# A change to a kernel

A Trainium2 kernel in Tile for eight cores. Each change is traced through the code before it is run; then its result is given, and at the end why.

## The inputs

From the reference program:

~~~python
D_MODEL = 1024
BATCH = 1
SEQ = 1024
DEPTH = 2
N_MIXERS = 4
DN_ALPHA = (2.0 * DEPTH) ** 0.25
DN_BETA = (8.0 * DEPTH) ** -0.25
LN_EPS = 1e-5
GDN_HEADS = 8
GDN_DK = D_MODEL // GDN_HEADS
GDN_DV = D_MODEL // GDN_HEADS
GDN_CONV = 4
GDN_CHUNK = 64
RET_HEADS = 4
RET_DK = D_MODEL // RET_HEADS
RET_DV = 2 * D_MODEL // RET_HEADS
RET_CHUNK = 128
RET_ROPE_BASE = 10000.0
GMLP_CHUNK = 128
GMLP_WIDTH = 2 * D_MODEL
GMLP_GROUPS = 8
SB_HEADS = 16
SB_DH = D_MODEL // SB_HEADS
SB_BLOCK = 128
FFN_HIDDEN = ((8 * D_MODEL // 3 + 255) // 256) * 256
FFN_CONV = 3
kernel_name = 'hybrid_interleaved_gdn_ret_gmlp_sb_trunk'
F32 = jnp.float32
~~~

The reference program's inputs, by name, type and shape, before any split over the cores:

~~~text
x: bfloat16 [1, 1024, 1024]
c: bfloat16 [1, 1024]
cond_w: bfloat16 [1024, 1024]
cond_b: bfloat16 [1024]
ada_w: bfloat16 [2, 1024, 6144]
ada_b: bfloat16 [2, 6144]
ln_g: bfloat16 [2, 2, 1024]
ln_b: bfloat16 [2, 2, 1024]
ffn_up: bfloat16 [2, 1024, 5632]
ffn_conv_w: bfloat16 [2, 3, 2816]
ffn_conv_b: bfloat16 [2, 2816]
ffn_down: bfloat16 [2, 2816, 1024]
gdn_w_in: bfloat16 [1024, 4112]
gdn_conv_w: bfloat16 [4, 3072]
gdn_a_log: bfloat16 [8]
gdn_dt_bias: bfloat16 [8]
gdn_norm_w: bfloat16 [128]
gdn_w_out: bfloat16 [1024, 1024]
ret_w_in: bfloat16 [1024, 6144]
ret_w_out: bfloat16 [2048, 1024]
gmlp_w_in: bfloat16 [1024, 4096]
gmlp_ln_g: bfloat16 [2048]
gmlp_ln_b: bfloat16 [2048]
gmlp_w_s: bfloat16 [8, 128, 128]
gmlp_b_s: bfloat16 [8, 128]
gmlp_w_out: bfloat16 [2048, 1024]
sb_w_in: bfloat16 [1024, 3072]
sb_w_out: bfloat16 [1024, 1024]
~~~

## The kernel

This version passes the check below. Parts that the changes do not touch are left out, as marked.

~~~python
import math
from contextlib import ExitStack
import ml_dtypes
import numpy as np
import concourse.bass as bass
from concourse import mybir
BF = mybir.dt.bfloat16
F32 = mybir.dt.float32
AF = mybir.ActivationFunctionType
OP = mybir.AluOpType
AX = mybir.AxisListType
GROUPS = [list(range(8))]
# ... lines 13 to 32 left out
def _lvmasks():
# ... lines 34 to 36 left out
    for lv in range(1, 7):
        s = 1 << lv
        out.append(-1.0 * (((i // s) % 2 == 1) & (i // (2 * s) == c // s)))
    return np.stack(out, 1)
def _rope():
    pos = np.arange(1024, dtype=np.float64)
    inv = 10000.0 ** (-np.linspace(0.0, 1.0, 128))
    ang = inv[:, None] * pos[None, :]
    c, s = np.cos(ang), np.sin(ang)
    tabs = []
    for h in range(4):
        lg = math.log(1.0 - 2.0 ** (-5.0 - h))
        up = np.exp(lg * pos)[None, :]
        dn = np.exp(-lg * pos)[None, :] / 16.0
        tabs.append(np.stack([c * up, s * up, c * dn, s * dn], 1))
# ... lines 52 to 58 stand in the diff
    identd = nc.inline_tensor(_bf(np.eye(128)), name="kident")
    maskd = nc.inline_tensor(_bf(_masks()), name="kmasks")
    lvd = nc.inline_tensor(_bf(_lvmasks()), name="klv")
    roped = nc.inline_tensor(_bf(_rope()), name="krope")
    def after(dma, trig):
        tc.add_manual_dep(
            dma.ins,
            trig.ins.name,
            mybir.DependencyInfo(mybir.DependencyClass.Sync, mybir.DependencyReason.DATA),
            reason="load behind the send",
        )
    tab_state = {"fence": None, "used": []}
    def nosync(a, b):
        tc.add_manual_dep(
            a.ins,
            b.ins.name,
            mybir.DependencyInfo(mybir.DependencyClass.NoSync, mybir.DependencyReason.DATA),
            reason="activation table order",
        )
    def act_set(name):
        f = S.preload_act_table_set(name)
        for u in tab_state["used"]:
            nosync(f, u)
        tab_state["fence"], tab_state["used"] = f, []
    def ACT(*a, **k):
        r = S.activation(*a, **k)
        if tab_state["fence"] is not None:
# ... lines 86 to 91 stand in the diff
            cc.wait_inc(cc.sems[0], inc, acquire=[dst])
        return cc.last_trigger
    def gather(dst, src, pat):
        return coll(dst, src, pat, "repeat")
    def a2a(dst, src, pat):
        return coll(dst, src, pat, "rearrange")
    with ExitStack() as st:
        pool = st.enter_context(tc.sbuf_pool(name="persist", bufs=1))
        wbig = st.enter_context(tc.sbuf_pool(name="wbig", bufs=4))
        pp = st.enter_context(tc.psum_pool(name="ps", bufs=5))
        def ps(name, dt=F32, n=512, tag="b"):
            return pp.tile([128, n], dt, name=name, tag=tag, bufs={"b": 5, "L": 2, "st": 1}[tag])
        warm = pool.tile([1, 2], F32, name="warm")
        V.memset(warm[:], 1.0)
        act_set("silu_and_others")
# ... lines 107 to 110 left out
        ident_t = pool.tile([128, 128], BF, name="ident")
        ident = ident_t[:]
# ... lines 113 to 136 left out
        P.memset(half[:], -0.5)
        P.memset(phalf[:], 0.5)
        P.memset(vf[:], 0.0)
# ... lines 140 to 144 left out
        wu = pool.tile([128, 8, 2, 352], BF, name="wu", tag="wu", bufs=1)
        pend = []
        def later(out_ap, in_ap):
            pend.append((out_ap, in_ap))
        def feed(trig, n):
            for o, i in pend[:n]:
                after(nc.sync.dma_start(out=o, in_=i), trig)
            del pend[:n]
        def load_w16(src_ap, name):
            t = wbig.tile([128, 8, 1024], BF, name=name, tag="w")
            for c in range(4):
                later(t[0:src_ap.shape[0], 2 * c:2 * c + 2, :], src_ap[:, 2 * c:2 * c + 2, :])
            return t
        def load_wu(l):
            t = wu if l == 0 else pool.tile([128, 8, 2, 352], BF, name="wu", tag="wu", bufs=1)
            upw = ins["ffn_up"][l].rearrange("(k p) n -> p k n", p=128)
            for kk in range(2):
                for g in range(2):
                    later(t[:, kk * 4:kk * 4 + 4, g, :], upw[:, kk * 4:kk * 4 + 4, bass.ds(pid * 352 + g * 2816, 352)])
            return t
        def load_wd(l, t):
            dn = ins["ffn_down"][l].rearrange("(r c) n -> c r n", r=8)
            return load_w16(dn[t * 128:t * 128 + (128 if t < 2 else 96)], f"wd{l}{t}")
        def rhs_(h, k):
            return hT[h][:, :, k, :]
        def tok_(n, k):
            return hG[n // 4][:, k, (n % 4) * 128:(n % 4) * 128 + 128]
        def bc(a):
            return a.unsqueeze(2).to_broadcast([128, 8, 128])
        with tc.sbuf_pool(name="gdn", bufs=1) as gp:
            def small(name):
                return gp.tile([128, 8], F32, name=name)
            ada = ins["ada_w"]
            win = ins["gdn_w_in"].rearrange("(k p) n -> p k n", p=128)
            xin = ins["x"][0].rearrange("(n p) f -> p n f", p=128)
# ... lines 180 to 183 left out
            cw = gp.tile([128, 8, 128], BF, name="cw", tag="sq")
# ... lines 185 to 191 left out
            nc.sync.dma_start(out=crow[:], in_=ins["c"][:, :])
            nc.sync.dma_start(out=cw[:], in_=ins["cond_w"].rearrange("(k p) n -> p k n", p=128))
            nc.sync.dma_start(out=adt[0], in_=ada[0, :, 0:2048])
            nc.scalar.dma_start(out=cb[:], in_=ins["cond_b"][:].unsqueeze(1))
            nc.scalar.dma_start(out=ident, in_=identd[:, :])
            for n in range(2):
                nc.sync.dma_start(out=xt[:, 2 * n:2 * n + 2, :], in_=xin[:, 2 * n:2 * n + 2, :])
            nc.scalar.dma_start(out=va[:], in_=ins["ada_b"].rearrange("l (k p) -> (l k) p", p=128))
            nc.scalar.dma_start(out=wabf[:], in_=win[:, :, 4096:4112].rearrange("p k (t h) -> p k t h", t=2))
            for g in range(3):
                nc.scalar.dma_start(out=vg[g * 4:g * 4 + 4, :], in_=ins["gdn_conv_w"][:, bass.ds(pida * 128 + g * 1024, 128)])
            nc.scalar.dma_start(out=alog[:, 0:1], in_=ins["gdn_a_log"][:].partition_broadcast(128))
            nc.scalar.dma_start(out=alog[:, 1:2], in_=ins["gdn_dt_bias"][:].partition_broadcast(128))
# ... lines 205 to 215 left out
            ACT(eb[:], pe2[:, 0:1], AF.Silu, bias=cbf[:])
            act_set("natural_log_exp_and_others")
            part = gp.tile([128, 96], F32, name="part")
            rec = gp.tile([128, 8, 96], F32, name="rec")
            def matvecs(q, pm, v0):
                for m in range(16):
                    v = v0 + m
# ... lines 223 to 225 left out
            V.tensor_copy(part[:, 0:16], pm[:, 0:16])
            trig0 = gather(rec[:, :, 0:16], part[:, 0:16], "R p f -> S p R f")
# ... lines 228 to 242 left out
            ld(nw[:], ins["gdn_norm_w"][:].partition_broadcast(128))
            xres = gp.tile([128, 1024], BF, name="xres")
            for h in range(2):
                ld(xres[h * 64:h * 64 + 64, :], ins["x"][0][bass.ds(pid * 64 + h * 512, 64), :])
            ld(vb[0:32, :], ins["ln_g"].rearrange("l i (k p) -> (l i k) p", p=128))
            ld(vb[32:64, :], ins["ln_b"].rearrange("l i (k p) -> (l i k) p", p=128))
            ld(vf[0:6, :], ins["ffn_conv_w"].rearrange("l j c -> (l j) c"))
            ld(vf[6:8, :], ins["ffn_conv_b"][:, :])
            wgo = load_w16(ins["gdn_w_out"].rearrange("(k p) n -> p k n", p=128), "wgo")
            load_wu(0)
            feed(trig0, 8)
            pv = ps("pv", BF)
            T.transpose(pv[:, 0:96], va[:], ident[0:96, 0:96])
            V.tensor_copy(vac[:], pv[:, 0:96])
            def x_tr(hf, kp):
                px = ps("px", BF, 1024)
                for k2 in range(2):
                    k = kp * 2 + k2
                    for n in range(4):
                        T.transpose(px[:, k2 * 512 + n * 128:k2 * 512 + n * 128 + 128], xt[:, hf * 4 + n, k * 128:(k + 1) * 128], ident)
                return px
            def x_ev(hf, kp, px):
                k = kp * 2
                V.tensor_scalar(hG[hf][:, k, :], px[:, 0:512], affA[:, 0, k:k + 1], mod[:, k:k + 1], OP.mult, OP.add)
                S.activation(hG[hf][:, k + 1, :], px[:, 512:1024], AF.Identity, scale=affA[:, 0, k + 1:k + 2], bias=mod[:, k + 1:k + 2])
# ... lines 268 to 272 left out
            ACT(nea[:], alog[:, 0:1], AF.Exp)
            V.tensor_reduce(mod[:, 0:16], rec[:, :, 0:16].rearrange("p r f -> p f r"), AX.X, OP.add)
# ... lines 275 to 278 left out
            raws = {}
            qkv = {}
            def proj(g, hf, eng):
                if hf == 0:
                    raws[g] = gp.tile([128, 1028], BF, name="raw", tag="raw", bufs=2)
                    P.memset(raws[g][:, 0:3], 0.0)
# ... lines 285 to 288 left out
                eng(raws[g][:, 3 + hf * 512:515 + hf * 512], pr[:])
            diag = gp.tile([128, 12, 128], BF, name="diag")
            def conv(g, hf):
                pc = ps("pc")
                for j in range(4):
                    T.matmul(pc[:], lhsT=diag[:, g * 4 + j, :], rhs=raws[g][:, hf * 512 + j:hf * 512 + j + 512], start=(j == 0), stop=(j == 3))
                th = gp.tile([128, 512], F32, name="th", tag="th", bufs=2)
                ACT(th[:], pc[:], AF.Tanh)
                V.scalar_tensor_tensor(qkv[g][:, hf * 512:hf * 512 + 512], th[:], 1.0, pc[:], OP.add, OP.mult)
            ab = gp.tile([128, 8, 2], F32, name="ab")
            pab = ps("pab", tag="L")
# ... lines 300 to 386 left out
            for t in range(3):
                w = 128 if t < 2 else 96
                T.transpose(pv3[0:w, 128 + t * 16:144 + t * 16], vf[:, t * 128:t * 128 + w], ident[0:16, 0:16])
# ... lines 390 to 393 left out
            P.tensor_scalar(nwh[:], nw[:], 0.5, 1.0, OP.mult, OP.mult)
# ... lines 395 to 400 left out
            xaT = [pool.tile([128, 8, 64], BF, name="xaT", tag=f"xaT{h}", bufs=2) for h in range(2)]
            def f_k():
                pk = ps("pk", BF, 1024)
                for n in range(8):
                    T.transpose(pk[:, n * 128:(n + 1) * 128], kT[:, n * 128:(n + 1) * 128], ident)
                kt = gp.tile([128, 8, 128], BF, name="kt", tag="kt")
                S.copy(kt[:], pk[:].rearrange("p (n d) -> p n d", n=8))
                P.tensor_mul(kxbv[:, :, 0:128], kt[:], bc(egc[:]))
                P.tensor_mul(kp_[:], kt[:], bc(ekd[:]))
            def f_v():
                pk = ps("pvt", BF, 1024)
                for n in range(8):
                    T.transpose(pk[:, n * 128:(n + 1) * 128], qkv[2][:, n * 128:(n + 1) * 128], ident)
                V.tensor_mul(kxbv[:, :, 128:256], pk[:].rearrange("p (n d) -> p n d", n=8), bc(nk[:]))
            def f_z(h2):
# ... lines 416 to 419 left out
                thz = gp.tile([128, 256], F32, name="thz", tag="thz", bufs=2)
                ACT(thz[:], pz[:, 0:256], AF.Tanh, scale=0.5)
                z2 = zs[:, 2 * h2:2 * h2 + 2, :]
                V.scalar_tensor_tensor(z2, thz[:].rearrange("p (n d) -> p n d", n=2), 1.0, pz[:, 0:256].rearrange("p (n d) -> p n d", n=2), OP.add, OP.mult)
                P.tensor_mul(z2, z2, nwh[:].unsqueeze(1).to_broadcast([128, 2, 128]))
            def f_q1():
                qT = qkv[0]
                sq = gp.tile([128, 1024], BF, name="sq", tag="sq", bufs=1)
                P.tensor_mul(sq[:], qT[:], qT[:])
# ... lines 429 to 434 left out
                return sq
            def f_q2(sq):
                pq = ps("pq")
                for n in range(8):
                    T.matmul(pq[:, n:n + 1], lhsT=sq[:, n * 128:(n + 1) * 128], rhs=onesb[:, 0:1], start=True, stop=True)
                V.tensor_scalar(ssqq[:], pq[:, 0:8], 1e-6, 1.28e-4, OP.add, OP.mult)
            def f_x():
                pk = ps("pxr", BF, 1024)
                for k in range(8):
                    T.transpose(pk[:, k * 128:(k + 1) * 128], xres[:, k * 128:(k + 1) * 128], ident)
                for h in range(2):
                    S.copy(xaT[h][:], pk[:].rearrange("p (n h d) -> p n h d", n=8, h=2)[:, :, h, :])
            hold = {}
            def mv(q):
                if q == 1:
                    hold["pm"] = ps("pm2", tag="L")
                matvecs(q, hold["pm"], (q - 1) * 16)
            def mv_send():
                V.tensor_copy(part[:, 16:96], hold["pm"][:, 0:80])
                gather(rec[:, :, 16:96], part[:, 16:96], "R p f -> S p R f")
            fill = [
# ... lines 456 to 461 left out
                lambda: hold.update(sq=f_q1()),
                lambda: (f_z(0), f_z(1)),
                lambda: f_q2(hold["sq"]),
# ... lines 465 to 469 left out
            ib = ident.unsqueeze(1).to_broadcast([128, 4, 128])
            for hf in range(2):
                am = gp.tile([128, 4, 128], BF, name="am", tag="am", bufs=2)
                V.tensor_mul(am[:], AT[:, hf * 4:hf * 4 + 4, :], msk[:, 2, :].unsqueeze(1).to_broadcast([128, 4, 128]))
# ... lines 474 to 476 left out
                for n in range(4):
                    T.transpose(pt0[:, n * 128:(n + 1) * 128], am[:, n, :], ident)
                V.tensor_sub(tt[:].rearrange("p (n d) -> p n d", n=4), ib, am[:])
                V.tensor_sub(tm[:].rearrange("p (n d) -> p n d", n=4), ib, pt0[:, 0:512].rearrange("p (n d) -> p n d", n=4))
                Tm.append(tm)
                TT.append(tt)
            for lv in range(1, 7):
                s = 1 << lv
                def sel(t, b, n=None, s=s):
                    v = t if n is None else t[:, n * 128:(n + 1) * 128]
                    return v.rearrange("p (m two s) -> p m two s", two=2, s=s)[:, :, b, :]
                us = []
                for hf in range(2):
                    U = gp.tile([128, 512], BF, name="U", tag="U", bufs=6)
                    P.memset(U[:], 0.0)
                    us.append(U)
                for hf in range(2):
# ... lines 494 to 496 left out
                    V.tensor_mul(
                        us[hf][:].rearrange("p (n m two s) -> p n m two s", n=4, two=2, s=s)[:, :, :, 0, :],
                        pu[:, 0:256].rearrange("p (n m s) -> p n m s", n=4, s=s),
                        lvm[:, lv - 1, :].rearrange("p (m s) -> p m s", s=s).unsqueeze(1).to_broadcast([128, 4, 64 // s, s]),
                    )
                for hf in range(2):
# ... lines 503 to 511 left out
                    for n in range(4):
                        T.matmul(pt2[:, n * 64:(n + 1) * 64], lhsT=U[:, n * 128:(n + 1) * 128], rhs=sel(TT[hf][:], 1, n), start=True, stop=False)
                        T.matmul(pt2[:, n * 64:(n + 1) * 64], lhsT=ident, rhs=sel(TT[hf][:], 1, n), start=False, stop=True)
                    S.copy(sel(TT[hf][:], 1), pt2[:, 0:256].rearrange("p (m s) -> p m s", s=s))
# ... lines 516 to 518 left out
            for h2 in range(4):
# ... lines 520 to 522 left out
                for n in (2 * h2, 2 * h2 + 1):
# ... lines 524 to 526 left out
                    else:
                        S.mul(wv[:, n, :], pws, sn[:, n:n + 1])
            for hf in range(2):
# ... lines 530 to 532 left out
                S.copy(XT[:, hf * 4:hf * 4 + 4, :], px2[:].rearrange("p (n d) -> p n d", n=4))
# ... lines 534 to 539 left out
            ga = [gp.tile([128, 8, 64], BF, name=f"ga{h}") for h in range(2)]
# ... lines 541 to 543 left out
            def chain(n, Sf):
                pc_ = ps("pC", tag="L")[:, 0:128]
# ... lines 546 to 549 left out
                Sf2 = gp.tile([128, 128], F32, name="Sf", tag="Sf", bufs=2)
# ... lines 551 to 553 left out
                else:
                    V.scalar_tensor_tensor(Sb[:], Sf[:], egl[:, n:n + 1], pc_, OP.mult, OP.add)
                    V.scalar_tensor_tensor(Sf2[:], Sf[:], egl[:, n:n + 1], pc_, OP.mult, OP.add)
                Sbs.append(Sb)
                return Sf2
            def post(h):
# ... lines 560 to 566 left out
                sqo = gp.tile([128, 512], F32, name="sqo", tag="th", bufs=2)
                S.activation(sqo[:], po[:], AF.Square)
                V.tensor_reduce(ssq[:, b:b + 4], sqo[:].rearrange("p (n d) -> p n d", n=4), AX.X, OP.add)
                V.scalar_tensor_tensor(rms[:, b:b + 4], ssq[:, b:b + 4], 1.0 / 128, ssqq[:, b:b + 4], OP.mult, OP.add)
                ACT(rms[:, b:b + 4], rms[:, b:b + 4], AF.Ln)
                ACT(rms[:, b:b + 4], rms[:, b:b + 4], AF.Exp, scale=-0.5)
                pg2 = ps("pg2", BF, 1024)
                for m in range(b, b + 4):
                    cm = slice((m % 4) * 128, (m % 4) * 128 + 128)
                    V.scalar_tensor_tensor(oss[:, m, :], po[:, cm], rms[:, m:m + 1], zs[:, m, :], OP.mult, OP.mult)
                    T.transpose(pg2[:, cm], oss[:, m, :], ident)
                S.copy(go[h][:].rearrange("p s t -> p (s t)"), pg2[:, 0:512])
                a2a(ga[h][:], go[h][:], "R p S f -> S p R f")
# ... lines 580 to 585 left out
            act_set("natural_log_exp_and_others")
# ... lines 587 to 590 left out
            V.tensor_reduce(mod[:, 16:96], rec[:, :, 16:96].rearrange("p r f -> p f r"), AX.X, OP.add)
            V.tensor_add(mod[:, 16:96], mod[:, 16:96], vac[:, 16:96])
            for i in range(4):
                c0 = (16, 40, 64, 88)[i]
                V.tensor_scalar_add(gcolT[:, i, :], mod[:, c0:c0 + 8], 1.0)
            for stg, (lnrow, shc) in {1: (0, 24), 2: (1, 48), 3: (2, 72)}.items():
                gcol = vcol[:, lnrow * 8:lnrow * 8 + 8]
                bcol = vcol[:, 32 + lnrow * 8:32 + lnrow * 8 + 8]
                sc = gp.tile([128, 8], F32, name="sc1p", tag="sc1p", bufs=2)
                V.tensor_scalar_add(sc[:], mod[:, shc + 8:shc + 16], 1.0)
                V.tensor_mul(affA[:, stg, :], gcol, sc[:])
                V.tensor_mul(affB[:, stg, :], bcol, sc[:])
                V.tensor_add(affB[:, stg, :], affB[:, stg, :], mod[:, shc:shc + 8])
            V.tensor_copy(lnG[:], vcol[:, 0:32])
# ... lines 605 to 644 stand in the diff
                        k += 1
                        S.activation(mine[:, k, :], xn[:, k, :], AF.Identity, scale=affA[:, stage, k:k + 1], bias=affB[:, stage, k:k + 1])
                        incs.append(cc.remote_dma_broadcast_einops(
                            hT[h][:, :, ks, :].rearrange("p r k t -> p r (k t)"), mine[:, ks, :].rearrange("p k t -> p (k t)"), remote_sem=cc.sems[q], repeat="R p f -> S p R f"))
                    for q in range(4):
                        cc.wait_inc(cc.sems[q], incs[q], acquire=[hT[h][:, :, 2 * q:2 * q + 2, :]])
                V.tensor_mul(xr[:], xn[:], lnG[:, gi * 8:gi * 8 + 8].unsqueeze(2).to_broadcast([128, 8, 64]))
# ... lines 652 to 671 stand in the diff
            if h == 0:
                V.tensor_copy(tails[t][0:w, :], gr[0:w, 512:514])
            cw_ = fcol[0:w, t, l * 3:l * 3 + 3]
            cvb = fcol[0:w, t, 6 + l:7 + l]
            cc_ = fp.tile([128, 512], BF, name="cc", tag="cc", bufs=3)
            sg = fp.tile([128, 512], BF, name="sg", tag="sg", bufs=3)
            act = fp.tile([128, 8, 64], BF, name="act", tag="act", bufs=3)
            V.tensor_scalar(cc_[0:w, :], gr[0:w, 2:514], cw_[:, 2:3], cvb, OP.mult, OP.add)
            V.scalar_tensor_tensor(cc_[0:w, :], gr[0:w, 1:513], cw_[:, 1:2], cc_[0:w, :], OP.mult, OP.add)
# ... lines 681 to 707 stand in the diff
                    later(wvg[:, :, g, :], wr[:, :, bass.ds(pid * 256 + 2048 + g * 2048, 256)])
# ... lines 709 to 781 stand in the diff
                            V.tensor_mul(stl[:, 0:128], pst[:, 0:128], msk[:, 0, :])
                            if w > 128:
                                S.copy(stl[:, 128:w], pst[:, 128:w])
# ... lines 785 to 808 stand in the diff
                    V.tensor_sub(var[:], p4[:, 1], var[:])
                    ACT(rst[:], var[:], AF.Ln, bias=epst[:, 1:2])
                    ACT(rst[:], rst[:], AF.Exp, scale=-0.5)
                    xh = rp_.tile([128, 16, 64], BF, name=f"xh{h}")
                    for u in range(4):
                        cs = slice(4 * u, 4 * u + 4)
                        V.tensor_sub(xh[:, cs], ro[:, cs], p4[:, 0, u].unsqueeze(1).to_broadcast([128, 4, 64]))
# ... lines 816 to 853 stand in the diff
                            else:
                                S.activation(yT[:, k, :], yT[:, k, :], AF.Identity, scale=vcol[:, 24 + k:25 + k], bias=vcol[:, 56 + k:57 + k])
                            T.transpose(pt[0:64, k * 128:(k + 1) * 128], yT[:, k, :], ident)
                        sl = slice(q * 512, q * 512 + 512)
                        (S.copy if q else V.tensor_copy)(yo[:, sl], pt[0:64, sl])
                        incs.append(cc.remote_dma_broadcast_einops(ev[:, :, sl], yo[:, sl], remote_sem=cc.sems[q], repeat="R p f -> S p R f"))
                    for q in range(2):
                        cc.wait_inc(cc.sems[q], incs[q], acquire=[ev[:, :, q * 512:q * 512 + 512]])
# ... lines 862 to 864 stand in the diff
~~~

## The check

Each version is built for the chip and then run in the instruction-level simulator with its race detector on. The run must end, and the outputs must be finite and agree with the reference within bounds. A version can fail by a data race, a semaphore race, a deadlock, NaN or inf, wrong values, a read of memory that it has not written, or a refusal by the build. The simulator fills memory that was never written with NaN and refuses most reads of bytes that still belong to an earlier tile. Tile gives a tile its slot at its first write; tiles of one tag take their slots in the order in which the code first writes them, while other ready work may be reordered; a deadlock over slots is found when the kernel is built.

## Change 1, to the kernel above

~~~diff
--- before.py
+++ after.py
@@ -52,7 +52,7 @@
     return np.stack(tabs, 0)
 def kernel(tc, ins, outs):
     nc = tc.nc
-    V, S, P, T = nc.vector, nc.scalar, nc.gpsimd, nc.tensor
+    V, S, P = nc.vector, nc.scalar, nc.gpsimd
     pid = nc.sync.partition_id()
     pidv = nc.vector.partition_id()
     out = outs[0]
@@ -86,6 +86,19 @@
             nosync(r, tab_state["fence"])
         tab_state["used"].append(r)
         return r
+    pe_state = {"on": False, "last": None}
+    class Ordered:
+        def _do(self, r):
+            if pe_state["on"]:
+                if pe_state["last"] is not None:
+                    nosync(r, pe_state["last"])
+                pe_state["last"] = r
+            return r
+        def matmul(self, *a, **k):
+            return self._do(nc.tensor.matmul(*a, **k))
+        def transpose(self, *a, **k):
+            return self._do(nc.tensor.transpose(*a, **k))
+    T = Ordered()
     def coll(dst, src, pat, kind):
         with tc.collective(replica_groups=GROUPS, shared_outs=[dst], sems=1) as cc:
             inc = cc.remote_dma_broadcast_einops(dst, src, remote_sem=cc.sems[0], **{kind: pat})
@@ -605,40 +618,50 @@
             V.tensor_copy(lnH[:], vcol[:, 32:64])
             wd = [load_wd(0, t) for t in range(3)]
             feed(trig0, 12)
-            def outproj(pairs):
-                py = ps("py", tag="L")
-                for i, (a, w) in enumerate(pairs):
+            def outproj(pairs, py=None, part=(0, 1)):
+                if py is None:
+                    py = ps("py", tag="L")
+                a0, a1 = (len(pairs) * part[0]) , (len(pairs) * part[1])
+                for i in range(int(round(a0)), int(round(a1))):
+                    a, w = pairs[i]
                     for c in range(8):
                         T.matmul(py[:, c * 64:(c + 1) * 64], lhsT=w[:, c * 128:(c + 1) * 128], rhs=a, start=(i == 0 and c == 0), stop=(i == len(pairs) - 1 and c == 7))
-                return py[:].rearrange("p (c t) -> p c t", c=8)
-            def ln_norm(py, h, gi, name):
+                return py
+            def ln_a(py, h, gi):
+                py = py[:].rearrange("p (c t) -> p c t", c=8)
                 tsq = pool.tile([128, 8, 2, 64], BF, name="tsq", tag="tsq", bufs=2)
                 yg = pool.tile([128, 8, 64], F32, name="yg", tag="yg", bufs=1)
-                pst = ps("pst", tag="st")
                 for c4 in range(2):
                     cs = slice(c4 * 4, c4 * 4 + 4)
                     V.tensor_mul(yg[:, cs], py[:, cs], gcolT[:, gi, cs].unsqueeze(2).to_broadcast([128, 4, 64]))
                     V.scalar_tensor_tensor(tsq[:, cs, 0, :], xaT[h][:, cs], ALPHA, yg[:, cs], OP.mult, OP.add)
                     S.activation(tsq[:, cs, 1, :], tsq[:, cs, 0, :], AF.Square)
+                return tsq
+            def ln_b(tsq):
+                pst = ps("pst", tag="st")
                 for c in range(8):
                     T.matmul(pst[:, 0:128], lhsT=meanw[:], rhs=tsq[:, c], start=(c == 0), stop=(c == 7))
+                return pst
+            def ln_rstd(pst):
                 var = pool.tile([128, 64], F32, name="var", tag="var", bufs=2)
                 rst = pool.tile([128, 64], F32, name="rst", tag="rst", bufs=2)
                 S.activation(var[:], pst[:, 0:64], AF.Square)
                 V.tensor_sub(var[:], pst[:, 64:128], var[:])
                 ACT(rst[:], var[:], AF.Ln, bias=epst[:, 0:1])
                 ACT(rst[:], rst[:], AF.Exp, scale=-0.5)
-                return tsq, pst[:, 0:64], rst
-            def ln_half(py, h, gi, stage):
+                return pst[:, 0:64], rst
+            def ln_c(tsq, pst, h, gi, stage):
                 xn = pool.tile([128, 8, 64], BF, name="xn", tag="xn", bufs=2)
                 mine = pool.tile([128, 8, 64], BF, name="mine", tag="mine", bufs=2)
                 xr = pool.tile([128, 8, 64], BF, name="xaT", tag=f"xaT{h}", bufs=2)
                 with tc.collective(replica_groups=GROUPS, shared_outs=[hflat[h][:]], sems=4) as cc:
-                    tsq, mean, rst = ln_norm(py, h, gi, stage)
+                    mean, rst = ln_rstd(pst)
                     incs = []
+                    for u in range(2):
+                        cs = slice(4 * u, 4 * u + 4)
+                        V.tensor_sub(xn[:, cs], tsq[:, cs, 0, :], mean.unsqueeze(1).to_broadcast([128, 4, 64]))
                     for q in range(4):
                         ks = slice(2 * q, 2 * q + 2)
-                        V.tensor_sub(xn[:, ks], tsq[:, ks, 0, :], mean.unsqueeze(1).to_broadcast([128, 2, 64]))
                         V.tensor_mul(xn[:, ks], xn[:, ks], rst[:].unsqueeze(1).to_broadcast([128, 2, 64]))
                         k = 2 * q
                         V.tensor_scalar(mine[:, k, :], xn[:, k, :], affA[:, stage, k:k + 1], affB[:, stage, k:k + 1], OP.mult, OP.add)
@@ -652,20 +675,27 @@
                 V.tensor_add(xr[:], xr[:], lnH[:, gi * 8:gi * 8 + 8].unsqueeze(2).to_broadcast([128, 8, 64]))
                 xaT[h] = xr
                 return cc.last_trigger
-            py = outproj([(ga[0][:, k, :], wgo[:, k, :]) for k in range(8)])
-            trig = ln_half(py, 0, 0, 1)
-            py = outproj([(ga[1][:, k, :], wgo[:, k, :]) for k in range(8)])
-            trig = ln_half(py, 1, 0, 1)
-        def ffn_up(l, fp, wu, h, t, rcs, tails, cc):
+            pe_state["on"] = True
+            py0 = outproj([(ga[0][:, k, :], wgo[:, k, :]) for k in range(8)])
+            tsq0 = ln_a(py0, 0, 0)
+            pst = ln_b(tsq0)
+            trig = ln_c(tsq0, pst, 0, 0, 1)
+            py1 = outproj([(ga[1][:, k, :], wgo[:, k, :]) for k in range(8)])
+            tsq1 = ln_a(py1, 1, 0)
+        def ffn_mm(wu, h, t, ks=range(8), pgu=None):
             w = 128 if t < 2 else 96
-            pgu = [ps("pf") for g in range(2)]
-            for k in range(8):
+            if pgu is None:
+                pgu = [ps("pf") for g in range(2)]
+            for k in ks:
                 for g in range(2):
                     T.matmul(pgu[g][0:w, :], lhsT=wu[:, k, g, t * 128:t * 128 + w], rhs=rhs_(h, k), start=(k == 0), stop=(k == 7))
+            return pgu
+        def ffn_act(l, fp, pgu, h, t, tails):
+            w = 128 if t < 2 else 96
             gr = fp.tile([128, 514], BF, name="gr", tag="gr", bufs=3)
             if h == 0:
                 V.memset(gr[:, 0:2], 0.0)
-                tails[t] = fp.tile([128, 2], BF, name=f"tail{t}")
+                tails[t] = fp.tile([128, 2], BF, name=f"tail{t}", tag=f"tail{t}", bufs=1)
             else:
                 V.tensor_copy(gr[0:w, 0:2], tails[t][0:w, :])
             S.copy(gr[0:w, 2:514], pgu[0][0:w, :])
@@ -681,27 +711,26 @@
             V.scalar_tensor_tensor(cc_[0:w, :], gr[0:w, 0:512], cw_[:, 0:1], cc_[0:w, :], OP.mult, OP.add)
             ACT(sg[0:w, :], cc_[0:w, :], AF.Silu)
             V.tensor_mul(act[0:w].rearrange("p s t -> p (s t)"), pgu[1][0:w, :], sg[0:w, :])
-            i = 3 * h + t
+            return act
+        def ffn_rc(fp):
+            return {(h, t): fp.tile([128, 8, 64], BF, name=f"rc{h}{t}", tag=f"rc{h}{t}", bufs=1) for h in range(2) for t in range(3)}
+        def ffn_coll(rcs, which):
+            return tc.collective(replica_groups=GROUPS, shared_outs=[rcs[h, t][0:128 if t < 2 else 96] for h, t in which], sems=len(which))
+        def ffn_send(cc, i, rcs, act, h, t):
+            w = 128 if t < 2 else 96
             incs = cc.remote_dma_broadcast_einops(rcs[h, t][0:w], act[0:w], remote_sem=cc.sems[i], rearrange="R p S f -> S p R f")
             cc.wait_inc(cc.sems[i], incs, acquire=[rcs[h, t][0:w]])
             return cc.last_trigger
-        def ffn_both(l, fp, wu, feeds):
-            rcs = {(h, t): fp.tile([128, 8, 64], BF, name=f"rc{h}{t}") for h in range(2) for t in range(3)}
-            tails = {}
-            with tc.collective(replica_groups=GROUPS, shared_outs=[rcs[h, t][0:128 if t < 2 else 96] for h in range(2) for t in range(3)], sems=6) as cc:
-                for h in range(2):
-                    for t in range(3):
-                        feed(ffn_up(l, fp, wu, h, t, rcs, tails, cc), feeds[3 * h + t])
-            return rcs
         def ffn_pairs(h, rcs, wd):
             return [(rcs[h, t][0:w, r, :], wd[t][0:w, r, :]) for t, w in ((0, 128), (1, 128), (2, 96)) for r in range(8)]
         hp = pid // 2
+        fp = st.enter_context(tc.sbuf_pool(name="ffn", bufs=1, reuse_waits="tile"))
         with tc.sbuf_pool(name="retw", bufs=1, reuse_waits="tile") as rw:
             wr = ins["ret_w_in"].rearrange("(k p) n -> p k n", p=128)
             wqk = rw.tile([128, 8, 2, 256], BF, name="wqk")
             wvg = rw.tile([128, 8, 2, 256], BF, name="wvg")
             tab = rw.tile([128, 4, 1024], BF, name="tab")
-            with tc.sbuf_pool(name="ffn0", bufs=1, reuse_waits="tile") as fp:
+            if True:
                 for g in range(2):
                     later(wqk[:, :, g, :], wr[:, :, bass.ds(hp * 256 + g * 1024, 256)])
                 for g in range(2):
@@ -709,73 +738,88 @@
                 for g in range(2):
                     later(tab[:, 2 * g:2 * g + 2, :], roped[bass.ds(hp, 1)].rearrange("o p f t -> p (o f) t")[:, 2 * g:2 * g + 2, :])
                 wro = [load_w16(ins["ret_w_out"].rearrange("(k p) n -> p k n", p=128)[:, 0:8], "wro0")]
+                rcs = ffn_rc(fp)
+                tails = {}
+                pst = ln_b(tsq1)
+                trig = ln_c(tsq1, pst, 1, 0, 1)
                 act_set("silu_and_others")
-                rcs = ffn_both(0, fp, wu, (2, 2, 2, 2, 2, 0))
+                acts = {}
+                for t in range(3):
+                    pgu = ffn_mm(wu, 0, t)
+                    acts[0, t] = ffn_act(0, fp, pgu, 0, t, tails)
+                hts = [(0, 0), (0, 1), (0, 2), (1, 0), (1, 1), (1, 2)]
+                with ffn_coll(rcs, hts) as cc:
+                    for i, (h, t) in enumerate(hts):
+                        if h == 1:
+                            pgu = ffn_mm(wu, h, t)
+                            acts[h, t] = ffn_act(0, fp, pgu, h, t, tails)
+                        feed(ffn_send(cc, i, rcs, acts[h, t], h, t), (2, 2, 2, 2, 2, 0)[i])
                 act_set("natural_log_exp_and_others")
-                for h in range(2):
-                    py = outproj(ffn_pairs(h, rcs, wd))
-                    trig = ln_half(py, h, 1, 2)
-                act_set("silu_and_others")
+                py0 = outproj(ffn_pairs(0, rcs, wd))
+                tsq0 = ln_a(py0, 0, 1)
+                py1 = outproj(ffn_pairs(1, rcs, wd), None, (0, 2 / 3))
+                pst = ln_b(tsq0)
+                outproj(ffn_pairs(1, rcs, wd), py1, (2 / 3, 1))
+                trig = ln_c(tsq0, pst, 0, 1, 2)
+                tsq1 = ln_a(py1, 1, 1)
             with tc.sbuf_pool(name="ret", bufs=1, reuse_waits="tile") as rp_:
-                wro.append(load_w16(ins["ret_w_out"].rearrange("(k p) n -> p k n", p=128)[:, 8:16], "wro1"))
-                wu1 = load_wu(1)
-                wd = [load_wd(1, t) for t in range(2)]
-                feed(trig, 2)
                 rot = [[rp_.tile([128, 1024], BF, name=f"rot{g}{d}") for d in range(2)] for g in range(2)]
                 qr, kr = rot
                 vtk = rp_.tile([128, 8, 256], BF, name="vtk")
                 mo = [[rp_.tile([128, 8, 2, 64], BF, name=f"mo{h}{g}") for g in range(2)] for h in range(2)]
                 mr = [[rp_.tile([128, 8, 2, 64], BF, name=f"mr{h}{g}") for g in range(2)] for h in range(2)]
-                def ret_qk(h):
+                def ret_qk(h, g):
                     sl = slice(h * 512, h * 512 + 512)
-                    for g in range(2):
-                        raws = [rp_.tile([128, 512], BF, name=f"rr{d}", tag=f"rr{d}", bufs=2) for d in range(2)]
-                        pr2 = [ps("prq") for d in range(2)]
-                        for k in range(8):
-                            for d in range(2):
-                                T.matmul(pr2[d][:], lhsT=wqk[:, k, g, d * 128:d * 128 + 128], rhs=rhs_(h, k), start=(k == 0), stop=(k == 7))
+                    raws = [rp_.tile([128, 512], BF, name=f"rr{d}", tag=f"rr{d}", bufs=2) for d in range(2)]
+                    pr2 = [ps("prq") for d in range(2)]
+                    for k in range(8):
                         for d in range(2):
-                            ev_ = S.copy(raws[d][:], pr2[d][:])
-                        feed(ev_, 2)
-                        c_, s_ = tab[:, 2 * g, sl], tab[:, 2 * g + 1, sl]
-                        for d in range(2):
-                            o = rot[g][d][:, sl]
-                            tmp = rp_.tile([128, 512], BF, name="rtmp", tag="rtmp", bufs=2)
-                            V.tensor_mul(o, raws[0][:], s_ if d else c_)
-                            V.tensor_mul(tmp[:], raws[1][:], c_ if d else s_)
-                            (V.tensor_add if d else V.tensor_sub)(o, o, tmp[:])
-                def ret_v(h):
+                            T.matmul(pr2[d][:], lhsT=wqk[:, k, g, d * 128:d * 128 + 128], rhs=rhs_(h, k), start=(k == 0), stop=(k == 7))
                     for d in range(2):
-                        pv_ = ps("pv_")
-                        for k in range(8):
-                            T.matmul(pv_[:], lhsT=wvg[:, k, 0, d * 128:d * 128 + 128], rhs=rhs_(h, k), start=(k == 0), stop=(k == 7))
-                        vT = rp_.tile([128, 512], BF, name="vT", tag="vT", bufs=2)
-                        feed(S.copy(vT[:], pv_[:]), 1)
-                        pvt = ps("pvt", BF, 1024)
-                        for m in range(4):
-                            T.transpose(pvt[:, m * 128:(m + 1) * 128], vT[:, m * 128:(m + 1) * 128], ident)
-                        V.tensor_copy(vtk[:, 4 * h:4 * h + 4, d * 128:d * 128 + 128], pvt[:, 0:512].rearrange("p (n d) -> p n d", n=4))
-                def ret_g(h):
+                        ev_ = S.copy(raws[d][:], pr2[d][:])
+                    feed(ev_, 2)
+                    c_, s_ = tab[:, 2 * g, sl], tab[:, 2 * g + 1, sl]
                     for d in range(2):
-                        pg_ = ps("pg_")
-                        for k in range(8):
-                            T.matmul(pg_[:], lhsT=wvg[:, k, 1, d * 128:d * 128 + 128], rhs=rhs_(h, k), start=(k == 0), stop=(k == 7))
-                        ACT(mo[h][1][:, :, d, :], pg_[:].rearrange("p (s t) -> p s t", s=8), AF.Silu)
-                def ret_attn(h):
-                    with tc.collective(replica_groups=GROUPS, shared_outs=[mr[h][0][:], mr[h][1][:]], sems=2) as cc:
-                        ret_attn_body(h, cc)
+                        o = rot[g][d][:, sl]
+                        tmp = rp_.tile([128, 512], BF, name="rtmp", tag="rtmp", bufs=2)
+                        V.tensor_mul(o, raws[0][:], s_ if d else c_)
+                        V.tensor_mul(tmp[:], raws[1][:], c_ if d else s_)
+                        (V.tensor_add if d else V.tensor_sub)(o, o, tmp[:])
+                def ret_vp(h, d):
+                    pv_ = ps("pv_")
+                    for k in range(8):
+                        T.matmul(pv_[:], lhsT=wvg[:, k, 0, d * 128:d * 128 + 128], rhs=rhs_(h, k), start=(k == 0), stop=(k == 7))
+                    vT = rp_.tile([128, 512], BF, name="vT", tag="vT", bufs=2)
+                    feed(S.copy(vT[:], pv_[:]), 1)
+                    return vT
+                def ret_vt(h, d, vT):
+                    pvt = ps("pvt", BF, 1024)
+                    for m in range(4):
+                        T.transpose(pvt[:, m * 128:(m + 1) * 128], vT[:, m * 128:(m + 1) * 128], ident)
+                    V.tensor_copy(vtk[:, 4 * h:4 * h + 4, d * 128:d * 128 + 128], pvt[:, 0:512].rearrange("p (n d) -> p n d", n=4))
+                def ret_g(h, d):
+                    pg_ = ps("pg_")
+                    for k in range(8):
+                        T.matmul(pg_[:], lhsT=wvg[:, k, 1, d * 128:d * 128 + 128], rhs=rhs_(h, k), start=(k == 0), stop=(k == 7))
+                    e_ = rp_.tile([128, 512], F32, name="ge", tag="ge", bufs=2)
+                    ACT(e_[:], pg_[:], AF.Exp, scale=-1.0)
+                    V.tensor_scalar(e_[:], e_[:], 1e30, 1.0, OP.min, OP.add)
+                    ACT(e_[:], e_[:], AF.Ln)
+                    ACT(e_[:], e_[:], AF.Exp, scale=-1.0)
+                    V.tensor_mul(mo[h][1][:, :, d, :], e_[:].rearrange("p (s t) -> p s t", s=8), pg_[:].rearrange("p (s t) -> p s t", s=8))
+                def ret_coll(h):
+                    return tc.collective(replica_groups=GROUPS, shared_outs=[mr[h][0][:], mr[h][1][:]], sems=2)
                 def ret_send(h, g, cc):
                     inc = cc.remote_dma_broadcast_einops(mr[h][g][:].rearrange("p s d t -> p s (d t)"), mo[h][g][:].rearrange("p s d t -> p s (d t)"), remote_sem=cc.sems[g], rearrange="R p S f -> S p R f")
                     cc.wait_inc(cc.sems[g], inc, acquire=[mr[h][g][:]])
                     return cc.last_trigger
-                def ret_attn_body(h, cc):
-                    feed(ret_send(h, 1, cc), 1)
+                def ret_scores(h):
                     sts = []
                     for j in range(4 * h + 4):
                         i0 = max(j * 128, 512 * h)
                         w = 512 * (h + 1) - i0
                         stl = rp_.tile([128, w], BF, name=f"ST{h}{j}")
-                        pst = ps("pst")
+                        pst = ps("psc")
                         for d in range(2):
                             T.matmul(pst[:, 0:w], lhsT=kr[d][:, j * 128:(j + 1) * 128], rhs=qr[d][:, i0:i0 + w], start=(d == 0), stop=(d == 1))
                         if j >= 4 * h:
@@ -785,24 +829,31 @@
                         else:
                             (S.copy if j % 2 else V.tensor_copy)(stl[:], pst[:])
                         sts.append((stl, w))
+                    return sts
+                def ret_o(h, sts):
                     for d in range(2):
                         po = ps("pro")
                         for j, (stl, w) in enumerate(sts):
                             T.matmul(po[:, 512 - w:512], lhsT=vtk[:, j, d * 128:d * 128 + 128], rhs=stl[:], start=(j == 0), stop=(j == len(sts) - 1))
                         (V.tensor_copy if d else S.copy)(mo[h][0][:, :, d, :], po[:].rearrange("p (s t) -> p s t", s=8))
-                    feed(ret_send(h, 0, cc), 2)
-                def ret_std(h):
+                def std_sq(h):
                     ro = mr[h][0][:].rearrange("p s d t -> p (s d) t")
-                    rgt = mr[h][1][:].rearrange("p s d t -> p (s d) t")
                     sq = rp_.tile([128, 16, 64], BF, name=f"rsq{h}")
                     for u in range(2):
                         S.activation(sq[:, 8 * u:8 * u + 8], ro[:, 8 * u:8 * u + 8], AF.Square)
+                    return sq
+                def std_stat(h, sq):
+                    ro = mr[h][0][:].rearrange("p s d t -> p (s d) t")
                     pst = ps("pstr", tag="st")
                     p4 = pst[:].rearrange("p (a h t) -> p a h t", a=2, h=4)
                     for a, src in ((0, ro), (1, sq)):
                         for hd in range(4):
                             for c in range(4):
                                 T.matmul(p4[:, a, hd, :], lhsT=meanr[:], rhs=src[:, 4 * hd + c, :], start=(c == 0), stop=(c == 3))
+                    return p4
+                def std_fin(h, p4):
+                    ro = mr[h][0][:].rearrange("p s d t -> p (s d) t")
+                    rgt = mr[h][1][:].rearrange("p s d t -> p (s d) t")
                     var = rp_.tile([128, 4, 64], F32, name="rvar", tag="rvar", bufs=2)
                     rst = rp_.tile([128, 4, 64], F32, name="rrst", tag="rrst", bufs=2)
                     S.activation(var[:], p4[:, 0], AF.Square)
@@ -816,38 +867,87 @@
                         V.tensor_mul(xh[:, cs], xh[:, cs], rst[:, u].unsqueeze(1).to_broadcast([128, 4, 64]))
                         V.tensor_mul(xh[:, cs], xh[:, cs], rgt[:, cs])
                     return [(xh[:, k, :], wro[k // 8][:, k % 8, :]) for k in range(16)]
-                ret_qk(0)
-                ret_v(0)
-                ret_g(0)
-                ret_g(1)
-                act_set("natural_log_exp_and_others")
-                ret_attn(0)
-                py = outproj(ret_std(0))
-                ln_half(py, 0, 2, 3)
-                ret_qk(1)
-                ret_v(1)
-                ret_attn(1)
-                py = outproj(ret_std(1))
-                trig = ln_half(py, 1, 2, 3)
+                ret_qk(0, 0)
+                pst = ln_b(tsq1)
+                ret_qk(0, 1)
+                trig = ln_c(tsq1, pst, 1, 1, 2)
+                wro.append(load_w16(ins["ret_w_out"].rearrange("(k p) n -> p k n", p=128)[:, 8:16], "wro1"))
+                wu1 = load_wu(1)
+                wd = [load_wd(1, t) for t in range(2)]
+                feed(trig, 2)
+                v0 = ret_vp(0, 0)
+                v1 = ret_vp(0, 1)
+                ret_vt(0, 0, v0)
+                s0 = ret_scores(0)
+                ret_g(0, 0)
+                ret_vt(0, 1, v1)
+                ret_g(0, 1)
+                ret_o(0, s0)
+                with ret_coll(0) as cc:
+                    feed(ret_send(0, 1, cc), 1)
+                    feed(ret_send(0, 0, cc), 2)
+                ret_qk(1, 0)
+                ret_qk(1, 1)
+                sq0 = std_sq(0)
+                p4 = std_stat(0, sq0)
+                v0 = ret_vp(1, 0)
+                op0 = std_fin(0, p4)
+                v1 = ret_vp(1, 1)
+                ret_vt(1, 0, v0)
+                s1 = ret_scores(1)
+                ret_vt(1, 1, v1)
+                ret_o(1, s1)
+                py0 = outproj(op0)
+                tsq0 = ln_a(py0, 0, 2)
+                ret_g(1, 0)
+                pst = ln_b(tsq0)
+                ret_g(1, 1)
+                trig = ln_c(tsq0, pst, 0, 2, 3)
+                with ret_coll(1) as cc:
+                    feed(ret_send(1, 1, cc), 1)
+                    feed(ret_send(1, 0, cc), 2)
+                sq1 = std_sq(1)
+                p4 = std_stat(1, sq1)
+                op1 = std_fin(1, p4)
+                wd.append(load_wd(1, 2))
+                rcs = ffn_rc(fp)
+                tails = {}
+                acts = {}
+                pgu = ffn_mm(wu1, 0, 0)
+                act_first = pgu
+                py1 = outproj(op1)
+                tsq1 = ln_a(py1, 1, 2)
+                pgu1 = ffn_mm(wu1, 0, 1, range(4))
+                pst = ln_b(tsq1)
+                ffn_mm(wu1, 0, 1, range(4, 8), pgu1)
+                trig = ln_c(tsq1, pst, 1, 2, 3)
                 act_set("silu_and_others")
-        with tc.sbuf_pool(name="ffn1", bufs=1, reuse_waits="tile") as fp:
-            wd.append(load_wd(1, 2))
-            rcs = ffn_both(1, fp, wu1, (2, 2, 2, 2, 2, 9))
+                acts[0, 0] = ffn_act(1, fp, act_first, 0, 0, tails)
+                acts[0, 1] = ffn_act(1, fp, pgu1, 0, 1, tails)
+                pgu = ffn_mm(wu1, 0, 2)
+                acts[0, 2] = ffn_act(1, fp, pgu, 0, 2, tails)
+        with tc.sbuf_pool(name="fin", bufs=1, reuse_waits="tile") as lp:
+            with ffn_coll(rcs, hts) as cc:
+                for i, (h, t) in enumerate(hts):
+                    if h == 1:
+                        pgu = ffn_mm(wu1, h, t)
+                        acts[h, t] = ffn_act(1, fp, pgu, h, t, tails)
+                    feed(ffn_send(cc, i, rcs, acts[h, t], h, t), (2, 2, 2, 2, 2, 9)[i])
             act_set("natural_log_exp_and_others")
-            for h in range(2):
-                py = outproj(ffn_pairs(h, rcs, wd))
-                yT = fp.tile([128, 8, 64], BF, name=f"yT{h}")
-                yo = fp.tile([64, 1024], BF, name=f"yo{h}")
-                ev = fp.tile([64, 8, 1024], BF, name=f"ev{h}")
+            def fin(tsq, pst, h):
+                yT = lp.tile([128, 8, 64], BF, name=f"yT{h}")
+                yo = lp.tile([64, 1024], BF, name=f"yo{h}")
+                ev = lp.tile([64, 8, 1024], BF, name=f"ev{h}")
                 with tc.collective(replica_groups=GROUPS, shared_outs=[ev[:]], sems=2) as cc:
-                    tsq, mean, rst = ln_norm(py, h, 3, 4)
+                    mean, rst = ln_rstd(pst)
                     incs = []
                     pt = ps("ptf", BF, 1024)
+                    for u in range(2):
+                        cs = slice(4 * u, 4 * u + 4)
+                        V.tensor_sub(yT[:, cs], tsq[:, cs, 0, :], mean.unsqueeze(1).to_broadcast([128, 4, 64]))
                     for q in range(2):
-                        for q2 in range(2):
-                            ks = slice(4 * q + 2 * q2, 4 * q + 2 * q2 + 2)
-                            V.tensor_sub(yT[:, ks], tsq[:, ks, 0, :], mean.unsqueeze(1).to_broadcast([128, 2, 64]))
-                            V.tensor_mul(yT[:, ks], yT[:, ks], rst[:].unsqueeze(1).to_broadcast([128, 2, 64]))
+                        ks = slice(4 * q, 4 * q + 4)
+                        V.tensor_mul(yT[:, ks], yT[:, ks], rst[:].unsqueeze(1).to_broadcast([128, 4, 64]))
                         for k in range(4 * q, 4 * q + 4):
                             if k % 2 == 0:
                                 V.tensor_scalar(yT[:, k, :], yT[:, k, :], vcol[:, 24 + k:25 + k], vcol[:, 56 + k:57 + k], OP.mult, OP.add)
@@ -862,3 +962,12 @@
                 for q in range(2):
                     sl = slice(q * 512, q * 512 + 512)
                     nc.sync.dma_start(out=out[0][h * 512:h * 512 + 512].rearrange("(r p) f -> p r f", p=64)[:, :, sl], in_=ev[:, :, sl])
+            py0 = outproj(ffn_pairs(0, rcs, wd))
+            tsq0 = ln_a(py0, 0, 3)
+            py1 = outproj(ffn_pairs(1, rcs, wd), None, (0, 2 / 3))
+            pst = ln_b(tsq0)
+            outproj(ffn_pairs(1, rcs, wd), py1, (2 / 3, 1))
+            fin(tsq0, pst, 0)
+            tsq1 = ln_a(py1, 1, 3)
+            pst = ln_b(tsq1)
+            fin(tsq1, pst, 1)
~~~

### Trace

1. Hunks, in order.
 - `T` becomes `Ordered`; with `pe_state["on"]` each matmul and transpose gets a NoSync edge to the one before.
 - `outproj` can be split by `part`; `ln_norm`/`ln_half` become `ln_a`, `ln_b`, `ln_rstd`, `ln_c` (tags "L", "st", `tsq`, `yg`, `xn`, `mine`).
 - `ffn_up`/`ffn_both` become `ffn_mm`, `ffn_act`, `ffn_rc`, `ffn_coll`, `ffn_send`; `rc*` and `tail*` get tags with bufs=1.
 - Pool `ffn` is opened through `st`, before `retw`, and stays open.
 - The retention helpers are split; `ret_g` builds silu from Exp and Ln with a new F32 tile `ge`, bufs=2.
 - The retention schedule is interleaved with the layer norms; the final stage uses pool `fin`.

2. Can the PE chain close a cycle over PSUM slots? `nosync(r, pe_state["last"])` points from newer to older. "st" has one slot. The order is `ln_b(tsq1)`, `std_stat(0)`, `ln_b(tsq0)`, `std_stat(1)`, `ln_b(tsq1)`; between each pair stand the readers of the earlier tile (`ln_rstd` and the subtraction in `ln_c`, or `std_fin`). No reader of a "st" tile follows a later "st" write in the code, so the chain closes no cycle there.

3. Tag "b" has five slots. The worst stretch is `pgu = ffn_mm(wu1, 0, 0)` (two), then `pgu1` (two), both held over `ln_c`: four held. `py1` uses "L" and `pst` uses "st". The third `ffn_mm(wu1, 0, 2)` needs two slots; one is free, and `ffn_act(1, fp, act_first, ...)` before it releases two. That fits.

4. The split accumulation: `ffn_pairs` has 3×8 = 24 pairs. `part=(0, 2/3)` runs i = 0..15 and `(2/3, 1)` runs 16..23. `start` is only at i=0, c=0; `stop` only at i=23, c=7. Between the parts `ln_b` writes its own bank; by the PSUM page of the Trainium skill a first matmul clears the bits of its own bank only. The partial sum survives.

5. `act` with bufs=3: three `acts[0, t]` exist before the collective. `acts[1, 0]` wants the first slot at i=3, after `ffn_send` at i=0 has read it. `rc` tiles in layer 1 reuse the layer-0 slots after both `outproj` calls have read them. No wait points backwards.

6. Are all weight loads issued before use? In ret, `pend` is empty while `ret_qk(0, 0)` and `ret_qk(0, 1)` call `feed(ev_, 2)`, so these issue nothing. Then 4 + 4 + 8 = 16 entries are queued. The feeds are 2, then 1+1 (vp), 1+2 (sends), 2+2 (qk of h=1), 1+1 (vp), 1+2 (sends): 16 exactly. `wro1` is out after the fourth, before `outproj(op0)`; `wu1` after the eighth, in the first qk of h=1, before `ffn_mm(wu1, ...)`. `wd12` takes the slot of `wro0`; it is fed by `ffn_send` after `outproj(op1)`. Every weight has its writer first.

7. `hT` lifetimes: `ret_g(1, d)` now reads `rhs_(1, k)` just before `ln_c(tsq0, pst, 0, 2, 3)`, which rewrites `hflat[0]` only. `hflat[1]` is rewritten by `ln_c(tsq1, pst, 1, 2, 3)`, later in the code. `ret_qk(0, 1)` reads `hT[0]` after its stage-2 broadcast. The data order holds.

8. `ret_g`: `e_` is clamped by `OP.min` with 1e30, then 1 is added; Ln and Exp(-1) give 1/(1+exp(-x)). The multiply has one PSUM operand, `pg_`, which is legal on the vector engine. The active set is `natural_log_exp_and_others`, which holds both functions.

9. Space: `ffn` no longer closes before `ret` opens, and `ge` is new. Does the sum fit? Bytes per partition:
 - `ffn`: rc 6×1024 = 6144; gr 1028 padded to 1056, ×3 = 3168; tails 3×32 = 96; cc, sg, act 9×1024 = 9216. Sum 18624.
 - `retw`: wqk, wvg, tab at 8192 each. Sum 24576.
 - `wbig`: 4×16384 = 65536.
 - `ret`: rot 8192, vtk 4096, mo 8192, mr 8192, rr 4096, rtmp 2048, vT 2048, ge 4096, ST (1280+3328)×2 = 9216, rsq 4096, rvar 2048, rrst 2048, xh 4096. Sum 62464.
 These four come to 171200.

10. The persistent pool, from printed shapes: wu 8·2·352·2 = 11264; xaT four of 1024 = 4096; tsq 2×2048 = 4096; yg 2048; var and rst 4×256 = 1024; xn 2048; mine 2048. Sum 26624. `hT` is allocated in lines left out; its views give 8 r × 8 k × 64 t in bf16, 8192 per half and 16384 in all, and its use after `gdn` closes makes it persistent. With it the pool holds at least 43008, before `ident` (256), the masks, `meanw`, `meanr`, `vcol`, `mod` and the affine tables.

11. Total: 171200 + 43008 = 214208, plus `ident` 214464, plus the smaller tables. The SBUF page gives 224 KiB active less 16 KiB of descriptor scratch, about 208 KiB = 212992. The excess is 1472 bytes before the small tables. Before the change the same moment held 22720 less (18624 of `ffn` and 4096 of `ge`): 191744 plus small tables, which fits.

12. Is the overlap real? `ret` is entered inside the `with` of `retw`, and `fp` was entered in `st`, whose exit is the kernel's end. Layer 1's `ffn_rc(fp)` and `ffn_act(1, fp, ...)` run inside the `ret` block, so the pools are needed together. Step 10 counted `hT` and `hG` as one buffer; separate buffers would only add to the sum.

13. The `fin` pool: yT 2048, yo 4096, ev 32768 = 38912, opened after `retw` closed; 65536 + 18624 + 38912 + 43008 is far below the limit. Only the `ret` block is too full.

14. Weighing: the PE chain, slots, loads and accumulation close. What remains is the SBUF sum, which does not depend on any schedule and would be met at build. Its margin is small and rests on the 208 KiB figure and on left-out allocations, so some doubt stays. The forecast is a refusal for lack of space when `ret` is laid out over the still open `ffn`.

Verdict before the run: the build refuses it (chance of passing: 36 in 100).

### Result

The version was refused by the build.

~~~text
ValueError: Not enough space for pool "ret" with 61 kb per partition, max_allocated=0 in MemoryType.SB. There was 51.78125 kb per partition left
Pool allocated at kernel.py:765
~~~

## Trying a fix

Steps 9 to 12 found this: "ret" needs their 62464 bytes, the message's 61 kb, against 51.78125 kb, or 53024 bytes, left beside the open `ffn`. At least 9440 bytes must go; `ret` tiles whose uses do not overlap can share slots while the new schedule stays.

~~~diff
--- before.py
+++ after.py
@@ -802,5 +802,5 @@
                     for k in range(8):
                         T.matmul(pg_[:], lhsT=wvg[:, k, 1, d * 128:d * 128 + 128], rhs=rhs_(h, k), start=(k == 0), stop=(k == 7))
-                    e_ = rp_.tile([128, 512], F32, name="ge", tag="ge", bufs=2)
+                    e_ = rp_.tile([128, 512], F32, name="ge", tag="ge", bufs=1)
                     ACT(e_[:], pg_[:], AF.Exp, scale=-1.0)
                     V.tensor_scalar(e_[:], e_[:], 1e30, 1.0, OP.min, OP.add)
@@ -819,5 +819,5 @@
                         i0 = max(j * 128, 512 * h)
                         w = 512 * (h + 1) - i0
-                        stl = rp_.tile([128, w], BF, name=f"ST{h}{j}")
+                        stl = rp_.tile([128, w], BF, name=f"ST{h}{j}", tag=f"ST{j - 4 * h}", bufs=1)
                         pst = ps("psc")
                         for d in range(2):
@@ -839,5 +839,5 @@
                 def std_sq(h):
                     ro = mr[h][0][:].rearrange("p s d t -> p (s d) t")
-                    sq = rp_.tile([128, 16, 64], BF, name=f"rsq{h}")
+                    sq = rp_.tile([128, 16, 64], BF, name=f"rsq{h}", tag="rsq", bufs=1)
                     for u in range(2):
                         S.activation(sq[:, 8 * u:8 * u + 8], ro[:, 8 * u:8 * u + 8], AF.Square)
@@ -855,11 +855,11 @@
                     ro = mr[h][0][:].rearrange("p s d t -> p (s d) t")
                     rgt = mr[h][1][:].rearrange("p s d t -> p (s d) t")
-                    var = rp_.tile([128, 4, 64], F32, name="rvar", tag="rvar", bufs=2)
-                    rst = rp_.tile([128, 4, 64], F32, name="rrst", tag="rrst", bufs=2)
+                    var = rp_.tile([128, 4, 64], F32, name="rvar", tag="rvar", bufs=1)
+                    rst = rp_.tile([128, 4, 64], F32, name="rrst", tag="rrst", bufs=1)
                     S.activation(var[:], p4[:, 0], AF.Square)
                     V.tensor_sub(var[:], p4[:, 1], var[:])
                     ACT(rst[:], var[:], AF.Ln, bias=epst[:, 1:2])
                     ACT(rst[:], rst[:], AF.Exp, scale=-0.5)
-                    xh = rp_.tile([128, 16, 64], BF, name=f"xh{h}")
+                    xh = rp_.tile([128, 16, 64], BF, name=f"xh{h}", tag="xh", bufs=1)
                     for u in range(4):
                         cs = slice(4 * u, 4 * u + 4)
~~~

The savings are 2048 (`ge`), 2560 (`ST`), 2048 (`rsq`), 2048 (`rvar`, `rrst`) and 2048 (`xh`), 10752 in all, so "ret" needs 51712 bytes of 53024. Each shared slot has its last reader before the next first write in the code, also along the PE chain: `ret_o(0)` before `ret_scores(1)`, `outproj(op0)` before `std_fin(1)`. The remaining risk is a second fault in the new schedule that the refusal hid. Chance of passing: 77 in 100.

The patched version passed the check.

The build now lays out `ret`, and the check passes; the patched version was not run on a chip. The patch cures the fault for the check and keeps the schedule. It gives up second slots for `ge`, `rvar` and `rrst` and separate `rsq`, `xh` and `ST` tiles, so later writes wait for earlier readers. No edit was tested alone. By count, either `rvar` or `rrst` could keep its second slot. `rr0` and `rr1` could also have supplied space.

## Why change 1 failed

Pools that are open together must fit in one partition; the rule comes from the message. Before the change, `ffn0` closed before `ret` opened, which protected these lines. Without the open `ffn`, 71648 bytes would have been left, enough for `ret` with `ge` or without it, so the longer life of `ffn` decides the case.

On a chip. The build refuses this version, so no program exists and nothing reaches a chip.

The trace in hindsight. Steps 9, 11 and 12 decided it: they give the size of `ret`, the sum over the limit and the overlap of the pools. Step 11's excess of 1472 bytes was a lower bound before "the smaller tables"; the real shortage is 9440. Steps 10 and 11 rested in part on left-out allocations (`hT` and the small tables), and the message settles that doubt. The slot, load and accumulation checks of steps 2 to 6 were not run on the refused version; the patched version passed with the same order of calls and fewer slots in `ret`.

To carry over. When a change moves a pool to an outer scope so that it outlives its old block, add its bytes to each pool opened later, at the fullest moment, together with any new tile there.
